# A change to a kernel

A Trainium2 kernel in raw Bass. Each change is traced through the code before it is run; then its result is given, and at the end why.

## The inputs

From the reference program:

~~~python
D_MODEL = 1024
BATCH = 1
SEQ = 256
DEPTH = 2
GRID_W = 64
CTX_LEN = 256
MIX_WIDTH = D_MODEL
MLSTM_WIDTH = MIX_WIDTH // 4
MLSTM_DH = 64
MLSTM_HEADS = MLSTM_WIDTH // MLSTM_DH
MLSTM_GATE_COLS = 2 * 2 * MLSTM_HEADS
HEAD_DIM = 64
ATTN_Q_WIDTH = MIX_WIDTH // 2
ATTN_HEADS = ATTN_Q_WIDTH // HEAD_DIM
ATTN_KV_HEADS = 2
ATTN_GROUP = ATTN_HEADS // ATTN_KV_HEADS
ATTN_KV_WIDTH = ATTN_KV_HEADS * HEAD_DIM
WINDOW = 128
WIN_BLOCK = 128
ROPE_BASE = 10000.0
ROPE_PAIRS = HEAD_DIM // 4
GLA_WIDTH = MIX_WIDTH // 4
GLA_DV = 64
GLA_HEADS = GLA_WIDTH // GLA_DV
GLA_DK = GLA_DV // 2
GLA_KEY_WIDTH = GLA_HEADS * GLA_DK
GLA_RANK = 16
GLA_TAU = 16.0
GLA_GATE_COLS = 2 * GLA_RANK
SCAN_CHUNK = 64
COL_SIZES = (MLSTM_WIDTH, MLSTM_WIDTH, MLSTM_WIDTH, MLSTM_WIDTH, MLSTM_GATE_COLS,
             ATTN_Q_WIDTH, ATTN_KV_WIDTH, ATTN_KV_WIDTH,
             GLA_KEY_WIDTH, GLA_KEY_WIDTH, GLA_WIDTH, GLA_WIDTH, GLA_GATE_COLS)
IN_COLS = sum(COL_SIZES)
D_FF = 2816
def setup_inputs(seed: int = 0) -> dict:
    key = jax.random.key(seed)
    ks = jax.random.split(key, 24)
    nrm = lambda k, shape, s=1.0: jax.random.normal(k, shape, jnp.float32) * s
    D = D_MODEL
    gate_base = jnp.stack([jnp.zeros((MLSTM_HEADS,), jnp.float32), jnp.linspace(3.0, 6.0, MLSTM_HEADS)])
    return {
        'x': nrm(ks[0], (BATCH, SEQ, D)),
        'c': nrm(ks[1], (BATCH, D)),
        'ctx': nrm(ks[2], (BATCH, CTX_LEN, D)),
        'c_ctx': nrm(ks[3], (D,)),
        'w_ada': nrm(ks[4], (DEPTH, D, 6 * D), ADA_INIT * D ** -0.5),
        'b_ada': nrm(ks[5], (DEPTH, 6 * D), 0.02),
        'w_in': nrm(ks[6], (DEPTH, D, IN_COLS), D ** -0.5),
        'mlstm_gate_b': gate_base[None, None] + nrm(ks[7], (DEPTH, 2, 2, MLSTM_HEADS), 0.1),
        'mlstm_norm_w': 1.0 + nrm(ks[8], (DEPTH, MLSTM_WIDTH), 0.02),
        'attn_sink': nrm(ks[9], (DEPTH, ATTN_HEADS), 0.5),
        'gla_gate_up': nrm(ks[10], (DEPTH, 2, GLA_RANK, GLA_KEY_WIDTH), GLA_RANK ** -0.5),
        'gla_gate_b': nrm(ks[11], (DEPTH, 2, GLA_KEY_WIDTH), 0.1),
        'gla_norm_w': 1.0 + nrm(ks[12], (DEPTH, GLA_WIDTH), 0.02),
        'w_out': nrm(ks[13], (DEPTH, MIX_WIDTH, D), DEEPNORM_BETA * MIX_WIDTH ** -0.5),
        'ln_w': 1.0 + nrm(ks[14], (DEPTH, 2, D), 0.02),
        'ln_b': nrm(ks[15], (DEPTH, 2, D), 0.02),
        'ffn_w_gu': nrm(ks[16], (N_DENSE, D, 2 * D_FF), D ** -0.5),
        'ffn_w_down': nrm(ks[17], (N_DENSE, D_FF, D), DEEPNORM_BETA * D_FF ** -0.5),
        'router_w': nrm(ks[18], (N_MOE, D, N_EXPERTS), D ** -0.5),
        'router_b': nrm(ks[19], (N_MOE, N_EXPERTS), 0.01),
        'moe_w_gu': nrm(ks[20], (N_MOE, N_EXPERTS, D, 2 * D_EXPERT), D ** -0.5),
        'moe_w_down': nrm(ks[21], (N_MOE, N_EXPERTS, D_EXPERT, D), DEEPNORM_BETA * D_EXPERT ** -0.5),
    }
def setup_inputs(seed=0):
    import zlib
    import numpy as np
    out = dict(_drawn_inputs(seed))
    spreads = {}
    factors = {'ctx': 2.805,
     'b_ada': 4.674,
     'mlstm_norm_w': 61.796,
     'attn_sink': 35.726,
     'gla_gate_up': 7.097,
     'gla_gate_b': 8.0,
     'gla_norm_w': 44.804,
     'router_b': 40.428}
    for name, (base, spread) in spreads.items():
        noise = np.random.default_rng([zlib.crc32(name.encode()), seed]).standard_normal(out[name].shape)
        drawn = base * np.exp(spread * noise) if base else spread * noise
        out[name] = jnp.asarray(drawn.astype(out[name].dtype))
    for name, factor in factors.items():
        out[name] = (out[name] * factor).astype(out[name].dtype)
    return out
~~~

## The kernel

This version passes the check below. Parts that the changes do not touch are left out, as marked.

~~~python
from contextlib import ExitStack
import numpy as np
import concourse.bass as bass
from concourse import mybir
from concourse.alu_op_type import AluOpType as ALU
ACT = mybir.ActivationFunctionType
# ... lines 7 to 12 stand in the diff
KT = D // P
NTOK = 512
NT = NTOK // P
# ... lines 16 to 23 left out
C_MQ, C_MK, C_MV, C_MO, C_MG = 0, 256, 512, 768, 1024
C_AQ, C_AK, C_AV = 1040, 1552, 1680
C_GQ, C_GK, C_GV, C_GG, C_GR = 1808, 1936, 2064, 2320, 2576
NIN = 2608
WC = 512
N_IN = -(-NIN // WC)
N_ADA = NMOD * D // WC
N_OUT = D // WC
FC = 256
D_FF = 2816
N_FF = D_FF // FC
NE = 8
D_EX = 3584
N_EX = D_EX // FC
# ... lines 38 to 44 left out
C_AT = {}
# ... lines 46 to 71 left out
        for half, pos in enumerate((tok // 64, tok % 64)):
# ... lines 73 to 85 left out
def bass_hymba(nc, x, c, ctx_in, c_ctx, w_ada, b_ada, w_in, mlstm_gate_b, mlstm_norm_w, attn_sink,
               gla_gate_up, gla_gate_b, gla_norm_w, w_out, ln_w, ln_b, ffn_w_gu, ffn_w_down,
# ... lines 88 to 95 stand in the diff
            row = t.shape[1]
            return bass.AP(tensor=t, offset=p0 * row + off, ap=[[row, np_]] + [list(d) for d in dims])
        X = sb("X", [P, NT * D])
        HT = sb("HT", [P, KT * NTOK])
        BIG = sb("BIG", [P, NT * NIN])
        GW = sb("GW", [P, 2 * KT * WC])
# ... lines 102 to 104 left out
        CS = sb("CS", [P, NCONST])
        SC = sb("SC", [P, 13072])
        MOD = sb("MOD", [P, DEPTH * 48 * 2])
        PRM = sb("PRM", [P, 844])
        ST = sb("ST", [P, 512])
# ... lines 110 to 115 stand in the diff
        ident = cst("ident")
        at = 0
# ... lines 118 to 137 left out
        g_loaded = [sem(f"g_loaded{s}{h}") for s in "01" for h in "ab"]
        g_free = [sem(f"g_free{s}") for s in "01"]
# ... lines 140 to 145 left out
        def sm(name):
            if name not in S:
                S[name] = sem(name)
            return S[name]
# ... lines 150 to 161 left out
        base = {}
# ... lines 163 to 173 left out
        def g_slot(n):
            return n % 2
        def gw(n, kt, a=0, w=WC):
# ... lines 177 to 182 stand in the diff
        N_TO = [len(o) for o in OUTS]
        X_READY = [0, 4, 8, 10]
        def chunk_of(d, k):
            return k if d == 0 else (3 - k if k < 4 else 11 - k)
# ... lines 187 to 193 stand in the diff
        GQT, GKF, GRT, GLG, GTMP, GB_, GEB, GNB, GKD, GKT = 0, 512, 1024, 2048, 3072, 4096, 5120, 6144, 7168, 8192
# ... lines 195 to 232 stand in the diff
                    body(e, e)
                    return
                has = eng.value_load(RI[0:1, bass.ds(e + 1, 1)], min_val=0, max_val=1)
                rank = eng.value_load(RI[0:1, bass.ds(e + 9, 1)], min_val=0, max_val=NE - 1)
                with eng.If(has > 0):
                    body(e, rank)
        def exp_gate(act, A, k, kk):
            b = k % 2
            act.wait_ge(sm("f_up"), kk + 1)
            if not (isinstance(kk, int) and kk < 2):
                act.wait_ge(sm("f_h"), kk - 1)
            A(view(SC, FE + b * FC, (1, FC)), bank[4 + b][:, 0:FC], ACT.Exp, scale=-1.0).then_inc(sm("f_exp"), 1)
        def copy_hT(act, A, k, kk):
            b = k % 2
            act.wait_ge(sm("f_tr"), kk + 1)
            A(view(SC, FHT + b * FC, (1, FC)), bank[6 + b][:, 0:FC], ACT.Copy).then_inc(sm("f_hT"), 1)
# ... lines 249 to 272 stand in the diff
                    sp.wait_ge(sm("f_down"), units)
                src = w[bass.ds(row, FC), :].rearrange("(k p) n -> p k n", p=P)
                sp.dma_start(view(DW, s * 2 * D, (D, 2), (1, D)), src).then_inc(d_loaded[s], 16)
# ... lines 276 to 282 left out
            for l in range(DEPTH):
                for i in range(N_IN):
                    by_rows(base["in", l] + i, None, w_in[l], i * WC, min(WC, NIN - i * WC))
                for i in range(N_OUT):
# ... lines 287 to 317 stand in the diff
            over = sp.value_load(RI[0:1, 0:1], min_val=0, max_val=1)
            with sp.If(over > 0):
                experts(1)
            for t in range(2):
                sp.wait_ge(sm("x_final"), t + 1)
# ... lines 323 to 339 left out
        def _(act):
            step = Steps(act, act_step)
            A = nc.scalar.activation
# ... lines 343 to 380 left out
            def gate_rows(i):
                for s in range(2):
                    for half in range(2):
                        k = i * 4 + s * 2 + half
                        act.wait_ge(sm("gate_mm"), k + 1)
                        A(view(GATE, s * D + half * 512, (1, 512)), bank[6 + half][:, :], ACT.Copy).then_inc(sm("gate_row"), 1)
            def h_context(u, l, six):
                for kt in range(KT):
# ... lines 389 to 394 stand in the diff
                    A(view(SC, CWA + b * 512, (1, 512)), bank[b][:, :], ACT.Copy).then_inc(sm("sw_copy"), 1)
                with act.Fori(0, NE // 2) as it:
                    for j in range(2):
                        act.wait_ge(sm("gx_mm"), blk * NE + it * 2 + j + 1)
# ... lines 399 to 402 left out
                        ins.then_inc(sm("gx_a"), 1)
# ... lines 404 to 411 stand in the diff
            for l in range(DEPTH):
                nto = N_TO[l]
# ... lines 414 to 424 stand in the diff
                      bias=prm("ib", (1, 1), off=2 * l + g, np_=64)).then_inc(sm("gates"), 1)
                for g in range(2):
                    act.wait_ge(sm("m_T"), l * 6 + g + 3)
                    A(view(SC, MQT + g * 512, (1, 512)), bank[2 + g][:, :], ACT.Copy).then_inc(sm("mq_T"), 1)
# ... lines 429 to 509 left out
                for kt in range(0, KT, 2):
                    act.wait_ge(sm("c_T"), l * KT + kt + 1)
                    A(view(HT, kt * 512 + t0 * P, (1, nto * P)), bank[kt % 4][:, t0 * P:512], ACT.Copy).then_inc(sm("c_act"), 1)
                act.wait_ge(sm("r_var"), 2 * l + 1)
                rstd("r_rstd", view(ST, 64 + 1, (2, nto)), view(ST, 80, (1, nto)), nto, 1.0)
                ln_rows(2 * l + 1)
# ... lines 516 to 526 stand in the diff
                    experts(0)
# ... lines 528 to 536 left out
        def _(dve):
# ... lines 538 to 566 left out
            def diagonals(i):
                l, j = divmod(i, 2)
                for s in range(2):
                    for half in range(2):
                        k = i * 4 + s * 2 + half
# ... lines 572 to 585 stand in the diff
                dve.wait_ge(sm("gate_row"), 4 * (i + 1))
# ... lines 587 to 612 left out
            def scans(dst, off_src, op0, op1, cumulate):
                def go(p0, o, n, initial):
                    s = 1 if p0 == 0 else -1
                    src = view(SC, off_src + o, (s, n), p0=p0, np_=32)
                    first = view(CS, C_AT["ones"][0], (0, n), p0=p0, np_=32) if cumulate else src
# ... lines 618 to 627 left out
            for l in range(DEPTH):
                outs = OUTS[l]
                nto = len(outs)
# ... lines 631 to 642 stand in the diff
                for g in range(2):
# ... lines 644 to 766 left out
                for g in range(2):
                    col = (C_MQ, C_GQ)[g]
                    V.memset(view(ST, 501, (1, 1)), 0.0).then_inc(sm("n_gate_free"), 1)
                    src = bigs(t0, nto, col, (1, 256)).rearrange("p t (h c) -> p (t h) c", h=4) if False else None
# ... lines 771 to 781 left out
                    gate = view(SC, NG, (1, 256 * nto))
# ... lines 783 to 792 left out
                    signal(V.tensor_tensor(bigs(t0, nto, col, (1, 256)), x2, gate2, ALU.mult), "cat", 2 * l + g + 1)
                for kt in range(1, KT, 2):
                    dve.wait_ge(sm("c_T"), l * KT + kt + 1)
# ... lines 796 to 802 stand in the diff
                    dve.wait_ge(sm("f_exp"), kk + 1)
                    st(V.tensor_scalar(e, e, 1.0, None, ALU.add))
                    st(V.reciprocal(e, e))
                    st(V.tensor_tensor(tmp, bank[4 + b][:, 0:FC], e, ALU.mult))
                    if not (isinstance(kk, int) and kk < 2):
                        dve.wait_ge(sm("f_tr"), kk - 1)
                    V.tensor_tensor(view(SC, FH + b * FC, (1, FC)), tmp, bank[4 + b][:, FC:2 * FC], ALU.mult).then_inc(sm("f_h"), 1)
                def add_down(k, kk, y):
                    dve.wait_ge(sm("f_down"), kk + 1)
                    if not (isinstance(kk, int) and kk == 0):
                        dve.wait_ge(sm("f_y"), kk * 2)
                    for half in range(2):
                        v = y(half)
# ... lines 816 to 825 stand in the diff
                    layer_norm(1, False)
                    continue
                dve.wait_ge(sm("r_mm"), 1)
                for i in range(2):
                    lo, top = view(ST, 200 + 8 * i, (1, 8)), view(ST, 216 + 8 * i, (1, 8))
# ... lines 831 to 858 left out
                step(V.tensor_tensor_scan(rank_f, view(CS, C_AT["ones"][0], (0, 8), np_=1), over_f, 0.0, ALU.mult, ALU.add))
                step(V.tensor_tensor(rank_f, rank_f, over_f, ALU.subtract))
                V.tensor_copy(RI[0:1, 0:17], view(ST, 352, (1, 17), np_=1)).then_inc(sm("overflow_known"), 1)
                def experts(st, blk):
# ... lines 863 to 880 left out
                    dve.wait_ge(sm("gx_d"), (blk + 1) * NE)
                    dve.wait_ge(sm("sw_copy"), 4 * (blk + 1))
                    k0 = SF + blk * NE * N_EX
                    n0 = st.n
# ... lines 885 to 902 stand in the diff
                                v = ysum(i, half * 512, 512)
                                V.tensor_tensor(v, v, bank[2 * i + half][:, :], ALU.add).then_inc(sm("s_add"), 1)
                        dve.wait_ge(sm("s_add"), r * 4 + 4 * (blk * NE + 1))
                        V.memset(view(ST, 501, (1, 1)), 0.0)
# ... lines 907 to 916 left out
        def _(pe):
            T = nc.tensor
            mm = nc.tensor.matmul
# ... lines 920 to 927 stand in the diff
            ins.then_inc(sm("start_T"), 1)
# ... lines 929 to 954 left out
            def gate_products(i):
                for s in range(2):
                    for half in range(2):
                        k = i * 4 + s * 2 + half
# ... lines 959 to 965 stand in the diff
                    if kt >= 2:
                        pe.wait_ge(sm("h_lat"), u * KT + kt - 1)
                        if 0 in tiles:
                            pe.wait_ge(sm("h_ctx"), u * KT + kt - 1)
# ... lines 970 to 972 left out
            for l in range(DEPTH):
                outs = OUTS[l]
                t0 = outs[0]
                if l == 0:
                    pe.wait_ge(sm("x_loaded"), 16 * NT)
                else:
# ... lines 979 to 1002 stand in the diff
                    for t in range(NT):
                        if g < 2:
                            for d in range(2):
                                ins = mm(bank[g][32 * d:32 * d + 32, t * P:(t + 1) * P], big(t, C_MG + 4 * g + 8 * d, 32),
                                         ident, start=True, stop=True)
# ... lines 1008 to 1015 left out
                def m_scores(h):
                    p0 = 64 * (h % 2)
                    if h:
                        pe.wait_ge(sm("m_w"), 3 * (8 * l + 2 * h))
                    for j in range(4):
                        dst = bank[1 + j][:, :] if j < 2 else bank[3][:, (j - 2) * 256:(j - 1) * 256]
# ... lines 1022 to 1176 left out
                for cc in range(N_OUT):
                    n = base["out", l] + cc
                    ready(n)
                    for t in outs:
                        for kt in range(KT):
                            ins = mm(bank[t * 2 + cc][:, :], view(HT, kt * 512 + t * P, (1, P)), gw(n, kt), start=kt == 0,
                                     stop=kt == KT - 1)
                        ins.then_inc(sm("o_mm"), 1)
                    pe.drain().then_inc(g_free[g_slot(n)], 1)
# ... lines 1186 to 1236 stand in the diff
                    for kt in range(KT):
                        ins = mm(bank[4][:, 8 * i:8 * i + 8], view(HT, kt * 512 + (2 + i) * P, (1, P)), prm("rw", (1, 8), off=8 * kt),
                                 start=kt == 0, stop=kt == KT - 1)
# ... lines 1240 to 1242 left out
                ones = cst("ones", n=P)
# ... lines 1244 to 1248 left out
                def experts(blk):
# ... lines 1250 to 1267 left out
                    pe.wait_ge(sm("gx_a"), blk * NE + NE)
                    pe.wait_ge(sm("gx_d"), blk * NE + NE)
# ... lines 1270 to 1285 stand in the diff
                                         start=True, stop=True)
                        ins.then_inc(sm("s_mm"), 1)
                        pe.wait_ge(sm("s_add"), r * 4 + 4 * (blk * NE + 1))
# ... lines 1289 to 1297 left out
def kernel(**inputs):
# ... lines 1299 to 1304 left out
    for name in _INS + ["constants"]:
        a = _np.ascontiguousarray(inputs[name]) if name != "constants" else constants()
        arrays[f"in_{name}_dram"] = a
        args.append(nc.dram_tensor(f"in_{name}_dram", a.shape, _mybir.dt.from_np(a.dtype), kind="ExternalInput").ap())
    for i, (shape, dtype) in enumerate(_OUTS):
        dt = _mybir.dt.from_np(_np.dtype(dtype))
        args.append(nc.dram_tensor(f"out_{i}_dram", shape, dt, kind="ExternalOutput").ap())
# ... lines 1312 to 1315 left out
~~~

## The check

Each version is built for the chip and then run in the instruction-level simulator with its race detector on. The run must end, and the outputs must be finite and agree with the reference within bounds. A version can fail by a data race, a semaphore race, a deadlock, NaN or inf, wrong values, a read of memory that it has not written, or a refusal by the build. The simulator fills memory that was never written with NaN and refuses most reads of bytes that still belong to an earlier tile.

## Change 1, to the kernel above

~~~diff
--- before.py
+++ after.py
@@ -7,6 +7,7 @@
 F32 = mybir.dt.float32
 I32 = mybir.dt.int32
 U32 = mybir.dt.uint32
+F32R = mybir.dt.float32r
 AX = mybir.AxisListType.X
 P = 128
 D = 1024
@@ -88,8 +89,12 @@
                router_w, router_b, moe_w_gu, moe_w_down, consts, out):
     es = ExitStack()
     with es:
+        PLACE = {}
         def sb(name, shape, dt=F32):
-            return es.enter_context(nc.sbuf_tensor(name, shape, dt))
+            t = es.enter_context(nc.sbuf_tensor(name, shape, dt))
+            PLACE[t.name] = nc.sbuf_base - shape[1] * 4
+            assert PLACE[t.name] % 32 == 0
+            return t
         def sem(name):
             return es.enter_context(nc.semaphore(name))
         def view(t, off, *dims, p0=0, np_=P):
@@ -110,6 +115,10 @@
         RI = sb("RI", [P, 24], I32)
         IDX = sb("IDX", [P, 16], U32)
         bank = [es.enter_context(nc.psum_tensor(f"bank{i}", [P, 512], F32)) for i in range(8)]
+        ROUNDED = {t.name: nc.alloc_sbuf_tensor_at(f"{t.name}_hi_lo", t.shape, F32R, offset=PLACE[t.name])
+                   for t in (X, HT, BIG, GW, SC)}
+        def rview(t, off, *dims, p0=0, np_=P):
+            return view(ROUNDED[t.name], off, *dims, p0=p0, np_=np_)
         def cst(name, p0=0, np_=P, n=None):
             o, w = C_AT[name]
             return view(CS, o, (1, n or w), p0=p0, np_=np_)
@@ -177,6 +186,45 @@
             return view(GW, (g_slot(n) * KT + kt) * WC + a, (1, w))
         def dw(m, k, half):
             return view(DW, ((m % 2) * 2 + k) * D + half * WC, (1, WC))
+        split_base = {("in", 0): 0, ("ff", 0): N_IN, ("in", 1): N_IN + N_FF, ("ex", 1): 2 * N_IN + N_FF}
+        def hi_at(stage, s, kt):
+            if stage == "in":
+                return SC, (s * KT + kt) * WC
+            if stage == "ff":
+                return SC, 2048 + (s * KT + kt) * WC
+            if s == 0:
+                return HT, kt * WC
+            return (X, kt * WC) if kt < 4 else (SC, SEL + (kt - 4) * WC)
+        def hi(stage, n, kt, w=WC):
+            t, o = hi_at(stage, g_slot(n), kt)
+            return rview(t, o, (1, w))
+        def lo(n, kt, w=WC):
+            return rview(GW, (g_slot(n) * KT + kt) * WC, (1, w))
+        def write_hi(act, stage, n, moved, half, w=WC):
+            s = g_slot(n)
+            act.wait_ge(g_loaded[2 * s + half], 32 * (n // 2 + 1) + (0 if moved is None else moved * 32))
+            t, o = hi_at(stage, s, 4 * half)
+            nc.scalar.activation(rview(t, o, (WC, 4), (1, w)),
+                                 view(GW, (s * KT + 4 * half) * WC, (WC, 4), (1, w)), ACT.Copy).then_inc(sm("w_hi"), 1)
+        def write_lo(dve, stage, n, i, moved, half, w=WC):
+            s = g_slot(n)
+            dve.wait_ge(sm("w_hi"), 2 * i + half + 1 + (0 if moved is None else moved * 4))
+            t, o = hi_at(stage, s, 4 * half)
+            at = (GW, (s * KT + 4 * half) * WC, (WC, 4), (1, w))
+            nc.vector.tensor_tensor(rview(*at), view(*at), view(t, o, (WC, 4), (1, w)), ALU.subtract).then_inc(sm("w_lo"), 1)
+        def tokens_hi(u, kt, a=0, n=512, view=rview):
+            t, o = (BIG, NT * D) if u == 1 else (SC, 8192)
+            return view(t, o + kt * 512 + a, (1, n))
+        def three_products(dst, lhs, rhs, w_lo_wait, pe):
+            out = []
+            for kt in range(KT):
+                if w_lo_wait is not None and kt % 4 == 0:
+                    pe.wait_ge(sm("w_lo"), w_lo_wait + kt // 4)
+                (lh, ll), (rh, rl) = lhs(kt), rhs(kt)
+                nc.tensor.matmul(dst, lh, rh, start=kt == 0, stop=False)
+                nc.tensor.matmul(dst, lh, rl, start=False, stop=False)
+                out.append(nc.tensor.matmul(dst, ll, rh, start=False, stop=kt == KT - 1))
+            return out
         OUTS = [list(range(NT)), [2, 3]]
         ATT = [[(i, j, half) for i in OUTS[l] for j in range(4) for half in range(2)] for l in range(DEPTH)]
         N_ATT = [len(a) for a in ATT]
@@ -187,7 +235,7 @@
         SF = NT * N_FF
         SCT = 2048
         ADAR = 1024
-        DIAG = 11264
+        DIAG = [(BIG, NT * NIN - 1024), (SC, 11264)]
         V1, ROWI, ROWF, ROWT, ROWB, ROWA, ROWM = 0, 1040, 1552, 2064, 2576, 3088, 3600
         MQT, MKT, ACOL, MD, MT, ROT = 4112, 5136, 6160, 6672, 10768, 11024
         AQT, AP_, APT = 0, 3072, 6672
@@ -195,38 +243,41 @@
         GKV, GS, GEL, GAT = 9216, 9216, 13056, 2048
         NG, NX, NSQ = 0, 1024, 2048
         FE, FH, FHT, FT = 0, 512, 1024, 1536
-        SEL, CWA, YE, XGS, CWS, SELW = 2048, 4096, 6144, 7168, 8192, 10240
+        SEL, CWA, YE, XGS, CWS, XGL, SELW = 2048, 4096, 6144, 7168, 8192, 8448, 10240
         XGA = 2 * D
-        def in_pairs(eng, first, second, inner=None):
+        def in_pairs(eng, first, second, inner=None, swap=False):
+            def step(k, kk):
+                if swap:
+                    second(k, kk)
+                first(k + 1, kk + 1)
+                if not swap:
+                    second(k, kk)
             first(0, 0)
             for k in range(2 * NT):
-                first(k + 1, k + 1)
-                second(k, k)
+                step(k, k)
             with eng.Fori(1, N_FF // 2) as it:
                 if inner:
                     inner(it)
                 for j in range(2 * NT):
-                    first(j + 1, it * 2 * NT + j + 1)
-                    second(j, it * 2 * NT + j)
+                    step(j, it * 2 * NT + j)
             k0 = (N_FF - 1) * NT
-            for k in range(k0, k0 + NT):
-                if k + 1 < k0 + NT:
-                    first(k + 1, k + 1)
-                second(k, k)
-        def one_expert(eng, k0, e, first, second, inner=None):
+            for k in range(k0, k0 + NT - 1):
+                step(k, k)
+            second(k0 + NT - 1, k0 + NT - 1)
+        def one_expert(eng, k0, e, first, step, last, inner=None):
             kk = e * N_EX + k0
             first(k0, kk)
-            with eng.Fori(0, N_EX // 2 - 1) as it:
+            step(k0, kk, True)
+            with eng.Fori(0, N_EX // 2 - 2) as it:
                 if inner:
                     inner(it)
-                for j in range(2):
-                    first(k0 + j + 1, kk + it * 2 + (j + 1))
-                    second(k0 + j, kk + it * 2 + j)
+                for j in range(1, 3):
+                    step(k0 + j, kk + it * 2 + j, True)
             if inner:
                 inner(None)
-            first(k0 + N_EX - 1, kk + (N_EX - 1))
-            second(k0 + N_EX - 2, kk + (N_EX - 2))
-            second(k0 + N_EX - 1, kk + (N_EX - 1))
+            step(k0 + N_EX - 3, kk + (N_EX - 3), True)
+            step(k0 + N_EX - 2, kk + (N_EX - 2), False)
+            last(k0 + N_EX - 1, kk + (N_EX - 1))
         def over_experts(eng, blk, body):
             with eng.Fori(0, NE) as e:
                 if not blk:
@@ -249,24 +300,23 @@
         block = es.enter_context(nc.Block())
         @block.sync
         def _(sp):
-            def weights(n, it, src_a, src_b, dst_a=None, dst_b=None):
+            def by_rows(n, it, w, col, width=WC):
+                v = w.rearrange("(k p) n -> p k n", p=P)
                 s = g_slot(n)
                 if n >= 2 or it is not None:
                     sp.wait_ge(g_free[s], n // 2 + (0 if it is None else it))
-                sp.dma_start(dst_a, src_a).then_inc(g_loaded[2 * s], 16)
-                sp.dma_start(dst_b, src_b).then_inc(g_loaded[2 * s + 1], 16)
-            def by_rows(n, it, w, col, width=WC):
-                v = w.rearrange("(k p) n -> p k n", p=P)
+                for q in range(4):
+                    sp.dma_start(view(GW, (s * KT + 2 * q) * WC, (WC, 2), (1, width)),
+                                 v[:, 2 * q:2 * q + 2, bass.ds(col, width)]).then_inc(g_loaded[2 * s + q // 2], 16)
+            def gate_up(n, it, w, hidden, row, col):
                 s = g_slot(n)
-                dst = [view(GW, (s * KT + 4 * h) * WC, (WC, 4), (1, width)) for h in range(2)]
-                src = [v[:, 4 * h:4 * h + 4, bass.ds(col, width)] for h in range(2)]
-                weights(n, it, src[0], src[1], dst[0], dst[1])
-            def gate_up(n, it, w, hidden, col, k_rows=None):
-                v = w.rearrange("(k p) n -> p k n", p=P)
-                s = g_slot(n)
-                dst = [view(GW, s * KT * WC + FC * h, (WC, KT), (1, FC)) for h in range(2)]
-                src = [v[:, :, bass.ds(col + hidden * h, FC)] for h in range(2)]
-                weights(n, it, src[0], src[1], dst[0], dst[1])
+                if not (it is None and n < 2):
+                    sp.wait_ge(g_free[s], n // 2 + (0 if it is None else it))
+                for h in range(2):
+                    v = w[bass.ds(row + 512 * h, 512), :].rearrange("(k p) n -> p k n", p=P)
+                    for c in range(2):
+                        sp.dma_start(view(GW, (s * KT + 4 * h) * WC + FC * c, (WC, 4), (1, FC)),
+                                     v[:, :, bass.ds(col + c * hidden, FC)]).then_inc(g_loaded[2 * s + h], 16)
             def down(m, units, w, row):
                 s = m % 2
                 if units is not None:
@@ -287,31 +337,37 @@
                     by_rows(base["out", l] + i, None, w_out[l], i * WC)
                 if l == 0:
                     for j in range(2):
-                        gate_up(base["ff", 0] + j, None, ffn_w_gu[0], D_FF, j * FC)
+                        gate_up(base["ff", 0] + j, None, ffn_w_gu[0], D_FF, 0, j * FC)
                         down(j, None, ffn_w_down[0], j * FC)
                     with sp.Fori(1, N_FF // 2) as it:
                         for j in range(2):
-                            gate_up(base["ff", 0] + j, it, ffn_w_gu[0], D_FF, it * 2 * FC + j * FC)
+                            gate_up(base["ff", 0] + j, it, ffn_w_gu[0], D_FF, 0, it * 2 * FC + j * FC)
                             down(j, it * 2 * NT + (j - 1) * NT, ffn_w_down[0], it * 2 * FC + j * FC)
                     i = N_FF - 1
-                    gate_up(base["ff", 0] + i, None, ffn_w_gu[0], D_FF, i * FC)
+                    gate_up(base["ff", 0] + i, None, ffn_w_gu[0], D_FF, 0, i * FC)
                     down(i, (i - 1) * NT, ffn_w_down[0], i * FC)
             def experts(blk):
                 n0, m0 = base["ff", 1] + blk * NE * N_EX, N_FF + blk * NE * N_EX
                 gu = moe_w_gu[0].rearrange("e d n -> (e d) n")
                 dn = moe_w_down[0].rearrange("e f n -> (e f) n")
                 def body(e, r):
-                    with sp.Fori(0, N_EX // 2) as it:
-                        for j in range(2):
-                            n, m = n0 + j, m0 + j
-                            moved = r * (N_EX // 2) + it
-                            s = g_slot(n)
-                            sp.wait_ge(g_free[s], n // 2 + moved)
-                            for h in range(2):
-                                src = gu[bass.ds(e * D, D), bass.ds(it * 2 * FC + (j * FC + D_EX * h), FC)]
-                                sp.dma_start(view(GW, s * KT * WC + FC * h, (WC, KT), (1, FC)),
-                                             src.rearrange("(k p) n -> p k n", p=P)).then_inc(g_loaded[2 * s + h], 16)
-                            down(m, moved * 2 + (SF + blk * NE * N_EX + j - 1), dn, e * D_EX + it * 2 * FC + j * FC)
+                    k0 = SF + blk * NE * N_EX
+                    def gate(i, it=None):
+                        at = r * (N_EX // 2) if it is None else r * (N_EX // 2) + it
+                        col = i * FC if it is None else it * 2 * FC + i * FC
+                        gate_up(n0 + i, at, gu, D_EX, e * D, col)
+                    def dwn(i, it=None):
+                        at = r * N_EX if it is None else r * N_EX + it * 2
+                        row = e * D_EX + i * FC if it is None else e * D_EX + it * 2 * FC + i * FC
+                        down(m0 + i, at + (k0 + i - 1), dn, row)
+                    gate(0)
+                    with sp.Fori(0, N_EX // 2 - 1) as it:
+                        for i in range(2):
+                            gate(i + 1, it)
+                            dwn(i, it)
+                    gate(N_EX - 1)
+                    dwn(N_EX - 2)
+                    dwn(N_EX - 1)
                 over_experts(sp, blk, body)
             experts(0)
             sp.wait_ge(sm("overflow_known"), 1)
@@ -389,6 +445,9 @@
                     act.wait_ge(sm("x_T"), u * KT + kt + 1)
                     A(view(HT, kt * 512, (1, 256)), bank[kt % 2][:, 0:256], ACT.Identity,
                       scale=mod(l, six + 1, kt, 0), bias=mod(l, six, kt, 0)).then_inc(sm("h_ctx"), 1)
+                    act.wait_ge(sm("h_ctx"), u * KT + kt + 1)
+                    act.wait_ge(sm("h_lat"), u * KT + kt + 1)
+                    A(tokens_hi(u, kt), view(HT, kt * 512, (1, 512)), ACT.Copy).then_inc(sm("h_hi"), 1)
             def slots_context(blk):
                 for b in range(4):
                     act.wait_ge(sm("sw_T"), 4 * blk + b + 1)
@@ -404,8 +463,29 @@
             def experts(blk):
                 slots_context(blk)
                 k0 = SF + blk * NE * N_EX
-                over_experts(act, blk, lambda e, r: one_expert(act, k0, r, lambda k, kk: exp_gate(act, A, k, kk),
-                                                               lambda k, kk: copy_hT(act, A, k, kk)))
+                n0 = base["ff", 1] + blk * NE * N_EX
+                def body(e, r):
+                    st = {"moved": r * (N_EX // 2)}
+                    def first(k, kk):
+                        for c in range(2):
+                            for half in range(2):
+                                write_hi(act, "ex", n0 + c, st["moved"], half)
+                        exp_gate(act, A, k, kk)
+                    def step(k, kk, more):
+                        if more:
+                            write_hi(act, "ex", n0 + k - k0 + 2, st["moved"], 0)
+                        copy_hT(act, A, k, kk)
+                        exp_gate(act, A, k + 1, kk + 1)
+                        if more:
+                            write_hi(act, "ex", n0 + k - k0 + 2, st["moved"], 1)
+                    def inner(it):
+                        st["moved"] = r * (N_EX // 2) if it is None else r * (N_EX // 2) + it
+                    A(rview(SC, XGS, (1, D)), BIG[:, bass.ds(e * D + XGA, D)], ACT.Copy).then_inc(sm("x_hi"), 1)
+                    one_expert(act, k0, r, first, step, lambda k, kk: copy_hT(act, A, k, kk), inner)
+                    act.wait_ge(sm("f_down"), r * N_EX + (k0 + N_EX))
+                    for half in range(2):
+                        A(view(SC, YE + half * 512, (1, 512)), bank[half][:, :], ACT.Copy).then_inc(sm("ye"), 1)
+                over_experts(act, blk, body)
             def rstd(name, src, dst, n, scale):
                 step(A(dst, src, ACT.Ln, scale=scale, bias=view(ST, 500, (1, 1))))
                 A(dst, dst, ACT.Exp, scale=-0.5).then_inc(sm(name), 1)
@@ -414,11 +494,17 @@
                 t0 = OUTS[l][0]
                 gate_rows(2 * l)
                 h_context(2 * l, l, 0)
+                for chunk in range(2):
+                    for half in range(2):
+                        write_hi(act, "in", base["in", l] + chunk, None, half)
                 for g in range(0, N_IN * NT, 2):
                     cchunk, t = divmod(g, NT)
                     w = min(WC, NIN - cchunk * WC)
                     act.wait_ge(sm("p_mm"), l * N_IN * NT + g + 1)
                     A(big(t, cchunk * WC, w), bank[4 + g % 4][:, 0:w], ACT.Copy).then_inc(sm("p_act"), 1)
+                    if t == 0 and 1 <= cchunk < N_IN - 1:
+                        for half in range(2):
+                            write_hi(act, "in", base["in", l] + cchunk + 1, None, half, min(WC, NIN - (cchunk + 1) * WC))
                 for g in range(2):
                     act.wait_ge(sm("m_T"), l * 6 + g + 1)
                     A(view(SC, ROWI + g * 512, (1, 512), np_=64), bank[g][0:64, :], ACT.Identity,
@@ -516,11 +602,17 @@
                 gate_rows(2 * l + 1)
                 if l == 0:
                     h_context(1, 0, 3)
+                    state = {"it": None}
+                    for half in range(2):
+                        write_hi(act, "ff", base["ff", 0], None, half)
                     def exp(k, kk):
                         exp_gate(act, A, k, kk)
+                        if k % NT == 2 and k < (N_FF - 1) * NT:
+                            for half in range(2):
+                                write_hi(act, "ff", base["ff", 0] + k // NT + 1, None if isinstance(kk, int) else state["it"], half)
                     def hT(k, kk):
                         copy_hT(act, A, k, kk)
-                    in_pairs(act, exp, hT)
+                    in_pairs(act, exp, hT, lambda it: state.update(it=it), swap=True)
                 else:
                     act.wait_ge(sm("r_diff"), 1)
                     A(view(ST, 136, (1, 2)), view(ST, 136, (1, 2)), ACT.Exp).then_inc(sm("r_exp"), 1)
@@ -572,14 +664,22 @@
                         if k >= 2:
                             dve.wait_ge(sm("gate_mm"), k - 1)
                         for q in range(4):
-                            ins = V.tensor_scalar(view(SC, DIAG + half * 512 + q * P, (1, P)), ident,
+                            ins = V.tensor_scalar(view(DIAG[j][0], DIAG[j][1] + half * 512 + q * P, (1, P)), ident,
                                                   mod(l, 3 * j + 2, half * 4 + q, s), None, ALU.mult)
                         ins.then_inc(sm("diag"), 1)
-            def h_latent(u, l, six):
+            def h_latent(u, l, six, split):
+                def low(kt):
+                    dve.wait_ge(sm("h_hi"), u * KT + kt + 1)
+                    at = (HT, kt * 512, (1, 512))
+                    V.tensor_tensor(rview(*at), view(*at), tokens_hi(u, kt, view=view), ALU.subtract).then_inc(sm("h_lo"), 1)
                 for kt in range(KT):
                     dve.wait_ge(sm("x_T"), u * KT + kt + 1)
                     V.tensor_scalar(view(HT, kt * 512 + 256, (1, 256)), bank[2 + kt % 2][:, 256:512],
                                     mod(l, six + 1, kt, 1), mod(l, six, kt, 1), ALU.mult, ALU.add).then_inc(sm("h_lat"), 1)
+                    if split and kt:
+                        low(kt - 1)
+                if split:
+                    low(KT - 1)
             def layer_norm(i, from_psum):
                 l = i // 2
                 outs = OUTS[l]
@@ -631,12 +731,19 @@
                 t0 = outs[0]
                 last = l == DEPTH - 1
                 diagonals(2 * l)
-                h_latent(2 * l, l, 0)
+                h_latent(2 * l, l, 0, True)
+                for c in range(2):
+                    for half in range(2):
+                        write_lo(dve, "in", base["in", l] + c, split_base["in", l] + c, None, half)
                 for g in range(1, N_IN * NT, 2):
                     cchunk, t = divmod(g, NT)
                     w = min(WC, NIN - cchunk * WC)
                     dve.wait_ge(sm("p_mm"), l * N_IN * NT + g + 1)
                     V.tensor_copy(big(t, cchunk * WC, w), bank[4 + g % 4][:, 0:w]).then_inc(sm("p_dve"), 1)
+                    if t == 1 and 1 <= cchunk < N_IN - 1:
+                        c = cchunk + 1
+                        for half in range(2):
+                            write_lo(dve, "in", base["in", l] + c, split_base["in", l] + c, None, half, min(WC, NIN - c * WC))
                 dve.wait_ge(sm("gates"), 2 * l + 2)
                 rf, rt = (view(SC, o, (1, 512), np_=64) for o in (ROWF, ROWT))
                 V.scalar_tensor_tensor(rt, rf, -1.0, rf, ALU.mult, ALU.min).then_inc(sm("f_abs"), 1)
@@ -796,7 +903,7 @@
                     V.tensor_copy(view(HT, kt * 512 + t0 * P, (1, nto * P)), bank[kt % 4][:, t0 * P:512]).then_inc(sm("c_dve"), 1)
                 layer_norm(2 * l, True)
                 diagonals(2 * l + 1)
-                h_latent(2 * l + 1, l, 3)
+                h_latent(2 * l + 1, l, 3, not last)
                 def hidden(st, k, kk):
                     b = k % 2
                     e, tmp = view(SC, FE + b * FC, (1, FC)), view(SC, FT + b * FC, (1, FC))
@@ -816,10 +923,19 @@
                         V.tensor_tensor(v, v, bank[half][:, :], ALU.add).then_inc(sm("f_y"), 1)
                 if not last:
                     step(V.memset(view(BIG, 0, (1, NT * D)), 0.0))
+                    state = {"it": None}
+                    for half in range(2):
+                        write_lo(dve, "ff", base["ff", 0], split_base["ff", 0], None, half)
                     def inner(it):
+                        state["it"] = it
                         step.loop = it * (3 * 2 * NT) - 3 * 2 * NT
                     def first(k, kk):
                         hidden(step, k, kk)
+                        if k % NT == 2 and k < (N_FF - 1) * NT:
+                            c = k // NT + 1
+                            for half in range(2):
+                                write_lo(dve, "ff", base["ff", 0] + c, split_base["ff", 0] + c,
+                                         None if isinstance(kk, int) else state["it"], half)
                         if not isinstance(kk, int) and k == 2 * NT:
                             step.leave(3 * 2 * NT * (N_FF // 2 - 2))
                     in_pairs(dve, first, lambda k, kk: add_down(k, kk, lambda half: ysum(k % NT, half * 512, 512)), inner)
@@ -885,18 +1001,35 @@
                     per_unit = 3
                     per_expert = per_unit * N_EX
                     def body(e, r):
+                        n0, i0 = base["ff", 1] + blk * NE * N_EX, split_base["ex", 1] + blk * NE * N_EX
+                        at = {"moved": r * (N_EX // 2)}
+                        def low(c, half):
+                            write_lo(dve, "ex", n0 + c, i0 + c, at["moved"], half)
+                        def first(k, kk):
+                            for c in range(2):
+                                for half in range(2):
+                                    low(c, half)
+                            hidden(st, k, kk)
+                        def pair(k, kk, more):
+                            if more:
+                                low(k - k0 + 2, 0)
+                            hidden(st, k + 1, kk + 1)
+                            if more:
+                                low(k - k0 + 2, 1)
                         def inner(it):
-                            st.loop = r * per_expert if it is None else r * per_expert + it * (2 * per_unit)
                             if it is None:
-                                st.n += 2 * per_unit * (N_EX // 2 - 2)
+                                st.loop = r * per_expert
+                                st.n += 2 * per_unit * (N_EX // 2 - 3)
+                                at["moved"] = r * (N_EX // 2)
+                            else:
+                                st.loop = r * per_expert + it * (2 * per_unit)
+                                at["moved"] = r * (N_EX // 2) + it
                         st.loop = r * per_expert
-                        for dst, src, n in ((view(SC, XGS, (1, D)), BIG[:, bass.ds(e * D + XGA, D)], 1),
-                                            (view(SC, CWS, (1, 2 * P)), SC[:, bass.ds(e * 256 + CWA, 256)], 1)):
-                            V.tensor_copy(dst, src).then_inc(sm("x_slots"), 1)
-                        V.memset(view(SC, YE, (1, D)), 0.0).then_inc(sm("x_slots"), 1)
-                        dve.wait_ge(sm("x_slots"), r * 3 + 3 * (blk * NE + 1))
-                        one_expert(dve, k0, r, lambda k, kk: hidden(st, k, kk),
-                                   lambda k, kk: add_down(k, kk, lambda half: view(SC, YE + half * 512, (1, 512))), inner)
+                        dve.wait_ge(sm("x_hi"), r + (blk * NE + 1))
+                        V.tensor_tensor(rview(SC, XGL, (1, D)), BIG[:, bass.ds(e * D + XGA, D)],
+                                        view(SC, XGS, (1, D)), ALU.subtract).then_inc(sm("x_slots"), 1)
+                        V.tensor_copy(view(SC, CWS, (1, 2 * P)), SC[:, bass.ds(e * 256 + CWA, 256)]).then_inc(sm("x_slots"), 1)
+                        one_expert(dve, k0, r, first, pair, lambda k, kk: None, inner)
                         dve.wait_ge(sm("s_mm"), r + blk * NE + 1)
                         for i in range(2):
                             for half in range(2):
@@ -920,8 +1053,8 @@
             def ready(n, it=None):
                 s = g_slot(n)
                 for h in range(2):
-                    v = 16 * (n // 2 + 1)
-                    pe.wait_ge(g_loaded[2 * s + h], v if it is None else it * 16 + v)
+                    v = 32 * (n // 2 + 1)
+                    pe.wait_ge(g_loaded[2 * s + h], v if it is None else it * 32 + v)
             pe.wait_ge(params, 16 * 21)
             for a, n, o in ((0, 16, 0), (P, 96, 16), (2 * P, 4, 112)):
                 ins = T.transpose(bank[0][:, o:o + n], view(SC, a, (1, P), np_=n), cst("ident", 0, n, n))
@@ -959,7 +1092,7 @@
                         pe.wait_ge(sm("diag"), k + 1)
                         if k >= 2:
                             pe.wait_ge(sm("gate_row"), k - 1)
-                        mm(bank[6 + half][:, :], cst("ones", n=P), view(SC, DIAG + half * 512, (1, 512)), start=True,
+                        mm(bank[6 + half][:, :], cst("ones", n=P), view(DIAG[i % 2][0], DIAG[i % 2][1] + half * 512, (1, 512)), start=True,
                            stop=True).then_inc(sm("gate_mm"), 1)
             def x_transposes(u, tiles):
                 for kt in range(KT):
@@ -979,24 +1112,23 @@
                     pe.wait_ge(sm("x_ready"), X_READY[2 * l])
                 gate_products(2 * l)
                 x_transposes(2 * l, range(NT))
-                pe.wait_ge(sm("h_ctx"), KT * (2 * l + 1))
-                pe.wait_ge(sm("h_lat"), KT * (2 * l + 1))
+                pe.wait_ge(sm("h_lo"), KT * (2 * l + 1))
                 for g in range(N_IN * NT):
                     cchunk, t = divmod(g, NT)
                     n = base["in", l] + cchunk
                     w = min(WC, NIN - cchunk * WC)
-                    if t == 0:
-                        ready(n)
                     if g >= 4:
                         pe.wait_ge(sm("p_dve" if g % 2 else "p_act"), 12 * l + (g - 4) // 2 + 1)
                     else:
                         pe.wait_ge(sm("gate_row"), 4 * (2 * l + 1))
-                    for kt in range(KT):
-                        ins = mm(bank[4 + g % 4][:, 0:w], view(HT, kt * 512 + t * P, (1, P)), gw(n, kt, 0, w),
-                                 start=kt == 0, stop=kt == KT - 1)
-                        if t == 0 and kt == 0 and cchunk:
-                            ins.then_inc(g_free[g_slot(n - 1)], 1)
-                    ins.then_inc(sm("p_mm"), 1)
+                    ins = three_products(bank[4 + g % 4][:, 0:w],
+                                         lambda kt: (tokens_hi(2 * l, kt, t * P, P),
+                                                     rview(HT, kt * 512 + t * P, (1, P))),
+                                         lambda kt: (hi("in", n, kt, w), lo(n, kt, w)),
+                                         2 * (split_base["in", l] + cchunk) + 1 if t == 0 else None, pe)
+                    if t == 0 and cchunk:
+                        ins[0].then_inc(g_free[g_slot(n - 1)], 1)
+                    ins[-1].then_inc(sm("p_mm"), 1)
                 pe.wait_ge(sm("p_act"), 12 * (l + 1))
                 pe.wait_ge(sm("p_dve"), 12 * (l + 1))
                 for g in range(6):
@@ -1186,51 +1318,54 @@
                 pe.wait_ge(sm("x_ready"), X_READY[2 * l] + N_TO[l])
                 gate_products(2 * l + 1)
                 x_transposes(2 * l + 1, outs)
-                def up(k, kk, n, moved, lhsT, first, frees):
+                def up(k, kk, stage, n, i, moved, lhs, first, frees):
                     b = k % 2
-                    if first:
-                        ready(n, moved)
                     if not (isinstance(kk, int) and kk < 2):
                         pe.wait_ge(sm("f_h"), kk - 1)
-                    for kt in range(KT):
-                        ins = mm(bank[4 + b][:, :], lhsT(kt), gw(n, kt), start=kt == 0, stop=kt == KT - 1)
-                        if kt == 0 and first and frees:
-                            ins.then_inc(g_free[g_slot(n - 1)], 1)
-                    ins.then_inc(sm("f_up"), 1)
-                def down(k, kk, m, moved, first, ends, n):
+                    w = None
+                    if first:
+                        w = 2 * i + 1 if moved is None else moved * 4 + (2 * i + 1)
+                    ins = three_products(bank[4 + b][:, :], lhs, lambda kt: (hi(stage, n, kt), lo(n, kt)), w, pe)
+                    if frees:
+                        ins[0].then_inc(g_free[g_slot(n - 1)], 1)
+                    ins[-1].then_inc(sm("f_up"), 1)
+                def down(k, kk, m, moved, first, frees, start, stop, before=None):
                     b = k % 2
                     pe.wait_ge(sm("f_h"), kk + 1)
                     for q in range(2):
                         ins = T.transpose(bank[6 + b][:, q * P:(q + 1) * P], view(SC, FH + b * FC + q * P, (1, P)), ident)
-                        if ends and q == 0:
-                            ins.then_inc(g_free[g_slot(n)], 1)
+                        if frees is not None and q == 0:
+                            ins.then_inc(g_free[g_slot(frees)], 1)
                     ins.then_inc(sm("f_tr"), 1)
                     if first:
                         v = 16 * (m // 2 + 1)
                         pe.wait_ge(d_loaded[m % 2], v if moved is None else moved * 16 + v)
                     pe.wait_ge(sm("f_hT"), kk + 1)
-                    if not (isinstance(kk, int) and kk == 0):
-                        pe.wait_ge(sm("f_y"), kk * 2)
+                    if before:
+                        before()
                     for half in range(2):
                         for q in range(2):
-                            ins = mm(bank[half][:, :], view(SC, FHT + b * FC + q * P, (1, P)), dw(m, q, half), start=q == 0,
-                                     stop=q == 1)
+                            ins = mm(bank[half][:, :], view(SC, FHT + b * FC + q * P, (1, P)), dw(m, q, half),
+                                     start=start and q == 0, stop=stop and q == 1)
                     ins.then_inc(sm("f_down"), 1)
                 if l == 0:
-                    pe.wait_ge(sm("h_ctx"), KT * 2)
-                    pe.wait_ge(sm("h_lat"), KT * 2)
-                    n0 = base["ff", 0]
+                    pe.wait_ge(sm("h_lo"), KT * 2)
+                    n0, i0 = base["ff", 0], split_base["ff", 0]
                     state = {"it": None}
                     def first(k, kk):
                         ch, t = divmod(k, NT)
                         moved = None if isinstance(kk, int) else state["it"]
-                        up(k, kk, n0 + ch, moved, lambda kt: view(HT, kt * 512 + t * P, (1, P)), t == 0, k > 0)
+                        up(k, kk, "ff", n0 + ch, i0 + ch, moved,
+                           lambda kt: (tokens_hi(1, kt, t * P, P), rview(HT, kt * 512 + t * P, (1, P))),
+                           t == 0, False)
                     def second(k, kk):
                         ch, t = divmod(k, NT)
                         moved = None if isinstance(kk, int) else state["it"]
-                        down(k, kk, ch, moved, t == 0, False, n0 + ch)
+                        def summed():
+                            if not (isinstance(kk, int) and kk == 0):
+                                pe.wait_ge(sm("f_y"), kk * 2)
+                        down(k, kk, ch, moved, t == 0, n0 + ch if t == 2 else None, True, True, summed)
                     in_pairs(pe, first, second, lambda it: state.update(it=it))
-                    pe.drain().then_inc(g_free[g_slot(n0 + N_FF - 1)], 1)
                     continue
                 pe.wait_ge(sm("h_lat"), KT * 4)
                 for i in range(2):
@@ -1270,16 +1405,22 @@
                     pe.wait_ge(sm("sw_copy"), 4 * (blk + 1))
                     n0, m0, k0 = base["ff", 1] + blk * NE * N_EX, N_FF + blk * NE * N_EX, SF + blk * NE * N_EX
                     def body(e, r):
-                        pe.wait_ge(sm("x_slots"), r * 3 + 3 * (blk * NE + 1))
+                        pe.wait_ge(sm("x_slots"), r * 2 + 2 * (blk * NE + 1))
+                        i0 = split_base["ex", 1] + blk * NE * N_EX
                         st = {"moved": r * (N_EX // 2)}
-                        def first(k, kk):
-                            up(k, kk, n0 + k - k0, st["moved"], lambda kt: view(SC, XGS + kt * P, (1, P)), True, k > k0)
-                        def second(k, kk):
-                            down(k, kk, m0 + k - k0, st["moved"], True, k == k0 + N_EX - 1, n0 + k - k0)
+                        def first(k, kk, frees=False):
+                            up(k, kk, "ex", n0 + k - k0, i0 + k - k0, st["moved"],
+                               lambda kt: (rview(SC, XGS + kt * P, (1, P)), rview(SC, XGL + kt * P, (1, P))),
+                               True, frees)
+                        def step(k, kk, more):
+                            first(k + 1, kk + 1, k == k0)
+                            down(k, kk, m0 + k - k0, st["moved"], True, n0 + k - k0 + 1, k == k0, False)
+                        def last(k, kk):
+                            down(k, kk, m0 + k - k0, st["moved"], True, None, False, True)
                         def inner(it):
                             st["moved"] = r * (N_EX // 2) if it is None else r * (N_EX // 2) + it
-                        one_expert(pe, k0, r, first, second, inner)
-                        pe.wait_ge(sm("f_y"), (r * N_EX + (k0 + N_EX)) * 2)
+                        one_expert(pe, k0, r, first, step, last, inner)
+                        pe.wait_ge(sm("ye"), r * 2 + 2 * (blk * NE + 1))
                         for i in range(2):
                             for half in range(2):
                                 ins = mm(bank[2 * i + half][:, :], view(SC, CWS + i * P, (1, P)), view(SC, YE + half * 512, (1, 512)),
~~~

### Trace

1. Hunks in order.
- F32R added.
- `sb` records `PLACE` and asserts 32-byte alignment.
- `ROUNDED` gives float32r aliases of X, HT, BIG, GW, SC.
- Helpers `hi_at`, `write_hi`, `write_lo`, `tokens_hi`, `three_products`; semaphores w_hi, w_lo, h_hi, h_lo.
- DIAG becomes BIG tail for j=0, SC 11264 for j=1; XGL = 8448.
- `in_pairs` gets `swap`; `one_expert` is re-peeled.
- SP: four DMAs per weight chunk, 32 per g_loaded half; expert loads reordered.
- ACT: token hi, weight hi, x_hi, ye. DVE: low parts, no expert add_down. PE: three products, new frees, bank 0/1 accumulation over an expert.

2. Load counts. `by_rows` puts q=0,1 on one semaphore and q=2,3 on the other, 16 each: 32 per chunk. `gate_up` gives each h two DMAs: 32. `ready` waits `32 * (n // 2 + 1)` and `write_hi` the same plus `moved * 32`. Every wait asks for the full total of all chunks loaded so far in that slot, and the next load in a slot needs g_free, so no partial count can meet it.

3. Layer input phase. NIN=2608, N_IN=6, last width 48. ACT writes hi for chunks 0,1, then chunk c+1 at (c, t=0) for c=1..4: chunks 2..5. The hi slot at SC `(s*8+kt)*512` spans 0..8191; tokens hi is 8192..12287; no overlap. Overwriting chunk c-1's hi follows `p_mm` of g=4c, after all products of c-1 in PE order, which the Trainium skill says complete in program order. GW chunk c-1 is freed by `ins[0]`, the third product of kt=0 at (c,0), also later. DVE lowers c+1 at g=4c+1 after w_hi 2i+half+1. PE waits w_lo 2i+1, then 2i+2. Middle trip c=3 in layer 0: chunk 4, w_hi 9 and 10, w_lo 9 and 10. Closed.

4. Tokens. ACT hi(kt) waits h_ctx and h_lat kt+1; DVE low(kt-1) comes after h_lat(kt), so there is no cycle. h_lo totals: u=0 gives 8, u=1 gives 16, u=2 gives 24; PE waits 8, 16, 24. u=3 passes `not last` = False, and the router reads plain HT. Closed.

5. DIAG. BIG has 10432 columns; the tail is 9408..10431, inside t=3's row. Products for g<4 wait `gate_row` 4*(2l+1), so no projection copy reaches the tail before gate_mm ends. In layer 0's FFN, ysum takes 0..4095 and tokens_hi(1) 4096..8191; neither meets 9408. Tokens_hi(1) overwrites projections only after x_T of u=1, which waits x_ready.

6. Dense FFN. N_FF=11. The peel does first 0..8: k=2 writes chunk 1, k=6 chunk 2. Trips it=1..4 write 2it+1 and 2it+2: 3..10. The tail has k>=40 and writes none. w_hi with `moved * 4` gives chunk 3 (it=1) the value 2(i0+1)+1+4 = 2(i0+3)+1. Right. Hi slots are SC 2048..10239, above FT's end at 2048 and below 11264.

7. Does the free at t==2 come too early? `down` for k=4c+2 runs after `first(4c+3)`, the last product of chunk c, so the transpose's increment is later in PE order. Chunk 10 gets it at k=42, replacing the drain. One free per chunk.

8. Can `swap=True` on ACT hang? ACT: exp0, hT0, exp1. PE: up0, up1, then transposes 0 wait f_h 1. DVE hidden0 needs f_exp 1 only. f_tr 1 follows, hT0, then exp1 with f_up 2 met. At k=4c+2 ACT waits the load of c+1, needing g_free of c-1 (unit 4c-2) and SP past `down(c)`, waiting f_down 4(c-1). Both are behind. No cycle.

9. Expert loop, N_EX=14. Steps: 0; Fori 5 trips of 1,2 giving 1..10; 11; 12 without more; last 13. Low chunks: 0,1 in first, 2..13 in steps 0..11. DVE hiddens: 1+1+10+1+1=14; one trip traced of five, so `st.n += 6 * 4` is right. SP: gate 0, six trips giving gates 1..12 and downs 0..11, then gate 13, downs 12,13. Frees: chunk 0 in step 0's up, chunks 1..13 in downs 0..12: 14 total.

10. Expert cycle test. ACT step k waits load k+2, needing chunk k free; for k=k0 that comes with up(k0+1), whose w_lo came from `first`. For k>k0 it comes in transposes k-1, needing hidden(k-1) and, ahead of them in PE order, up(k). SP before gate(k+2) does dwn(k), waiting for unit k-2. All are behind ACT's position. The free also proves PE has finished with hi(k), so overwriting it is safe.

11. Hi places for experts: HT; X 0..2047; SC 2048..4095 (SEL). X tiles 0,1 are dead by then: after `x_transposes(2 * l, range(NT))`, layer 1 reads only tiles 2 and 3, since outs is [2,3]. SEL is read by the gather products; ACT's loop waits gx_mm up to (blk+1)*8 before `body`. XGL 8448..9471 lies after CWS (256 columns) and below SELW 10240.

12. Does ACT's new read `BIG[:, bass.ds(e * D + XGA, D)]` have an order? No gx_a or gx_d wait is printed between slots_context and body. For block 0, e=0 is first; bank reuse in the gather would have PE wait for expert 0's copies before gx_mm 8, but those lines are left out. Later e are covered: ACT passed f_up, and PE waits gx_a and gx_d of NE before its body. In block 1 the first e might be late, which is exposed only if overflow occurs. Not fully closed.

13. Expert buffers. XGS rewrite by ACT follows the previous f_down; PE had waited x_slots, so DVE's read of XGS ended too. XGL and CWS rewrite follows s_mm. x_slots is 2 per expert and PE waits r*2+2. YE is written after f_down; the earlier s_mm reading YE is older in PE order. PE waits ye r*2+2 before overwriting banks 0,1.

14. Accumulation. Banks 0 and 1 get `start` only at k==k0, q=0, each half its own bank; up uses 4,5 and transposes 6,7, so no first_mm clears them midway. The s_mm matmul starts after ye, and the next expert waits s_add. Three products drop only lo*lo, a small term.

15. Build. `PLACE` assumes `sbuf_base` ends unpadded: PRM is 3376 bytes, not a multiple of 32, so a padded end would trip the assert, while an aligned start with unpadded end passes. The allocator is not printed; the Trainium skill does not say. No rule in the Trainium skill bars the float32r operands.

16. Forecast: counts, slots and frees agree everywhere traced. The riskiest new access is ACT's read of the gathered rows; for later experts it is closed by `pe.wait_ge(sm("gx_d"), blk * NE + NE)` through f_up, and for expert 0 most likely by bank reuse. The next risks are the alignment assert and block 1. A pass is the likelier result.

Verdict before the run: it passes the check (chance of passing: 77 in 100).

### Result

The version read memory that it had not written, or went out of bounds.

~~~text
RuntimeError: Attempt to read data for sbuf tensor SC (id: 14) accessed memory that's potentially conflicting with
  - SC_hi_lo_53 (line 118, 
~~~

## Trying a fix

The message, which is cut, refuses a read made through `SC` of bytes that conflict with `SC_hi_lo_53`, the alias that `ROUNDED` allocates at line 118. So bytes written under one tensor name are read under the other. The first such read is in layer 0: ACT writes `tokens_hi(u, kt)` through `rview` at `SC` column 8192, then DVE's `low(kt)` reads it with `tokens_hi(u, kt, view=view)`, through plain `SC`. Semaphore `h_hi` orders them, so order is not at fault. The same slip stands in `write_lo`, whose `view(t, o, ...)` reads what `write_hi` wrote through `rview`, and in the expert body, which reads `XGS` plainly. A repair has to read each high part under the name that wrote it; writing it plainly instead would leave PE's float32r reads with the mismatch.

~~~diff
--- before.py
+++ after.py
@@ -212,5 +212,5 @@
             t, o = hi_at(stage, s, 4 * half)
             at = (GW, (s * KT + 4 * half) * WC, (WC, 4), (1, w))
-            nc.vector.tensor_tensor(rview(*at), view(*at), view(t, o, (WC, 4), (1, w)), ALU.subtract).then_inc(sm("w_lo"), 1)
+            nc.vector.tensor_tensor(rview(*at), view(*at), rview(t, o, (WC, 4), (1, w)), ALU.subtract).then_inc(sm("w_lo"), 1)
         def tokens_hi(u, kt, a=0, n=512, view=rview):
             t, o = (BIG, NT * D) if u == 1 else (SC, 8192)
@@ -672,5 +672,5 @@
                     dve.wait_ge(sm("h_hi"), u * KT + kt + 1)
                     at = (HT, kt * 512, (1, 512))
-                    V.tensor_tensor(rview(*at), view(*at), tokens_hi(u, kt, view=view), ALU.subtract).then_inc(sm("h_lo"), 1)
+                    V.tensor_tensor(rview(*at), view(*at), tokens_hi(u, kt), ALU.subtract).then_inc(sm("h_lo"), 1)
                 for kt in range(KT):
                     dve.wait_ge(sm("x_T"), u * KT + kt + 1)
@@ -1028,5 +1028,5 @@
                         dve.wait_ge(sm("x_hi"), r + (blk * NE + 1))
                         V.tensor_tensor(rview(SC, XGL, (1, D)), BIG[:, bass.ds(e * D + XGA, D)],
-                                        view(SC, XGS, (1, D)), ALU.subtract).then_inc(sm("x_slots"), 1)
+                                        rview(SC, XGS, (1, D)), ALU.subtract).then_inc(sm("x_slots"), 1)
                         V.tensor_copy(view(SC, CWS, (1, 2 * P)), SC[:, bass.ds(e * 256 + CWA, 256)]).then_inc(sm("x_slots"), 1)
                         one_expert(dve, k0, r, first, pair, lambda k, kk: None, inner)
~~~

All three subtractions now read the high part through the alias that wrote it, at the same addresses and with the same waits, so no count or space changes. Their first input keeps the plain name under which DMA, ACT or DVE wrote it. The new risk is a float32r input beside a float32 one. A left-out read that spans stale alias bytes, or the order of ACT's gathered-row read, could still show. A pass is likelier than not. Chance of passing: 71 in 100.

The patched version passed the check.

The pass confirms that no refused read remains in the executed path and that the build takes a float32r input beside a float32 one. The three edits were only run together, so none is proven alone. The patch quiets the check: addresses, bytes, waits and order stay as they were, and the patched version was not run on a chip. It gives up no overlap and no part of the change; no printed call now overrides the `view=rview` default of `tokens_hi`.

## Why change 1 failed

The rule is the check's own: most reads through one tensor of bytes held by another are refused, this one included, whatever semaphores order the two. Before the change no printed line laid a second tensor over X, HT, BIG, GW or SC, so in the printed code the case could not arise there.

On a chip only the checker's objection falls away: `PLACE` gives both names one address, the Trainium skill's SBUF page describes an operand as a start address and step/count pairs, and `h_hi`, `w_hi` and `x_hi` order write before read.

The trace in hindsight. No step asked under which name each hi byte is written and read. Step 1 noted "float32r aliases" and stopped. Step 4 took up exactly the failing pair, "ACT hi(kt) waits h_ctx and h_lat kt+1; DVE low(kt-1) comes after h_lat(kt)", but tested only order and cycles. Step 3 did the same for `write_lo`, and step 13 for XGS.

It was assumed that two tensors over one address are one memory to the checker. `def tokens_hi(u, kt, a=0, n=512, view=rview)`, beside the call with `view=view`, showed writer and reader using different tensors.

Step 15 looked at the aliases only for alignment and for the float32r dtype. Its assert concern did not occur: the version built and reached a read. Steps 12 and 16 left block 1's early read of BIG open as a possible second fault; that code is unchanged in the patched version, whose pass shows nothing about the overflow path unless it ran.

To carry over. When a change lays a second tensor over an existing one's bytes, list for each region the name of its last writer and of every reader. Most reads through the other name are refused by this simulator even when semaphores order them.
